# A change to a kernel

A Trainium2 kernel in raw Bass. Each change is traced through the code before it is run; then its result is given, and at the end why.

## The inputs

From the reference program:

~~~python
D_MODEL = 1024
BATCH = 1
SEQ = 256
DEPTH = 2
N_META = 16
N_A_LAYERS = DEPTH // 2
N_B_LAYERS = DEPTH - N_A_LAYERS
M_HEADS = 4
M_DV = D_MODEL // M_HEADS
M_DK = M_DV // 2
M_CHUNK = 64
GATE_CAP = 15.0
M_PROJ = 2 * M_HEADS * M_DK + 2 * D_MODEL + 2 * M_HEADS
F_HEADS = 16
F_HD = D_MODEL // F_HEADS
Q_BLOCK = 128
N_GROUPS = 4
EXP_PER_GROUP = 4
N_EXPERTS = N_GROUPS * EXP_PER_GROUP
TOP_K_IN_GROUP = 2
D_EXPERT = D_MODEL // 4
EPS = 1e-6
NEG = -1e30
kernel_name = "mlstm_fox_yoco_hmoe_trunk"
_drawn_inputs = setup_inputs
def setup_inputs(seed: int = 0) -> dict:
    key = jax.random.key(seed)
    ks = jax.random.split(key, 24)
    f32 = jnp.float32
    def nrm(k, shape, fan):
        return jax.random.normal(k, shape, f32) * (fan ** -0.5)
    def gain(k, shape):
        return 1.0 + 0.02 * jax.random.normal(k, shape, f32)
    NA, NB = N_A_LAYERS, N_B_LAYERS
    kb1, kb2 = jax.random.split(ks[4])
    m_b_gate = jnp.concatenate([
        -2.0 + 0.5 * jax.random.normal(kb1, (NA, M_HEADS), f32),
        jax.random.uniform(kb2, (NA, M_HEADS), f32, 3.0, 6.0)], axis=-1)
    return {
        "x": jax.random.normal(ks[0], (BATCH, SEQ, D_MODEL), f32),
        "meta_tokens": jax.random.normal(ks[1], (N_META, D_MODEL), f32),
        "norm_mix": gain(ks[2], (DEPTH, D_MODEL)),
        "norm_ffn": gain(ks[3], (DEPTH, D_MODEL)),
        "m_w_in": nrm(ks[5], (NA, D_MODEL, M_PROJ), D_MODEL),
        "m_b_gate": m_b_gate,
        "m_g_out": gain(ks[6], (NA, M_HEADS, M_DV)),
        "m_w_out": nrm(ks[7], (NA, D_MODEL, D_MODEL), D_MODEL),
        "kv_norm": gain(ks[8], (D_MODEL,)),
        "kv_w": nrm(ks[9], (D_MODEL, 2 * D_MODEL + F_HEADS), D_MODEL),
        "kv_b_f": jax.random.uniform(ks[10], (F_HEADS,), f32, 1.0, 6.0),
        "k_norm": gain(ks[11], (F_HD,)),
        "f_w_q": nrm(ks[12], (NB, D_MODEL, D_MODEL), D_MODEL),
        "f_q_norm": gain(ks[13], (NB, F_HD)),
        "f_w_o": nrm(ks[14], (NB, D_MODEL, D_MODEL), D_MODEL),
        "moe_w_group": nrm(ks[15], (DEPTH, D_MODEL, N_GROUPS), D_MODEL),
        "moe_b_group": 0.01 * jax.random.normal(ks[16], (DEPTH, N_GROUPS), f32),
        "moe_w_router": nrm(ks[17], (DEPTH, D_MODEL, N_EXPERTS), D_MODEL),
        "moe_b_router": 0.01 * jax.random.normal(ks[18], (DEPTH, N_EXPERTS), f32),
        "moe_w_gate": nrm(ks[19], (DEPTH, N_EXPERTS, D_MODEL, D_EXPERT), D_MODEL),
        "moe_w_up": nrm(ks[20], (DEPTH, N_EXPERTS, D_MODEL, D_EXPERT), D_MODEL),
        "moe_w_down": nrm(ks[21], (DEPTH, N_EXPERTS, D_EXPERT, D_MODEL), D_EXPERT),
    }
def setup_inputs(seed=0):
    import zlib
    import numpy as np
    out = dict(_drawn_inputs(seed))
    spreads = {}
    factors = {'kv_norm': 5.565, 'k_norm': 4.201, 'f_q_norm': 7.382}
    for name, (base, spread) in spreads.items():
        noise = np.random.default_rng([zlib.crc32(name.encode()), seed]).standard_normal(out[name].shape)
        drawn = base * np.exp(spread * noise) if base else spread * noise
        out[name] = __import__('jax').numpy.asarray(drawn.astype(out[name].dtype))
    for name, factor in factors.items():
        out[name] = (out[name] * factor).astype(out[name].dtype)
    return out
~~~

## The kernel

This version passes the check below. Parts that the changes do not touch are left out, as marked.

~~~python
import concourse.bass as bass
from concourse import mybir
from contextlib import ExitStack
F32 = mybir.dt.float32
BF16 = mybir.dt.bfloat16
I32 = mybir.dt.int32
ALU = mybir.AluOpType
ACT = mybir.ActivationFunctionType
AX = mybir.AxisListType
P = 128
D = 1024
KB = D // P
# ... lines 13 to 18 left out
MH, MDK, MDV = 4, 128, 256
GATE_CAP = 15.0
FH, FHD = 16, 64
NE, NG, EPG = 16, 4, 4
FE = 256
CAP = 64
OVF = (NT + CAP - 1) // CAP - 1
XROWS = 2 * NT + (OVF + 1) * CAP
HALF = D // 2
# ... lines 28 to 30 left out
GRP = RING // EU
def build(nc, io, out):
    ctx = ExitStack()
    with ctx:
# ... lines 35 to 37 left out
        def sem(name):
            if name not in sems:
                sems[name] = ctx.enter_context(nc.semaphore(name))
            return sems[name]
        ring = sb("ring", [P, RING, KB * UC])
        h = sb("h", [P, 3, D])
        xr = sb("xr", [P, 3, D])
        xT = sb("xT", [P, KB, NT])
        qk_area = sb("qk_area", [P, 2, KB * NT])
        qT = qk_area[:, 0, :].rearrange("p (j t) -> p j t", t=NT)
        kT = qk_area[:, 1, :].rearrange("p (j t) -> p j t", t=NT)
        xg = [qk_area[:, 0, b * HALF:(b + 1) * HALF] for b in range(GRP)]
        ye = [qk_area[:, 1, b * HALF:(b + 1) * HALF] for b in range(GRP)]
        gate_area = sb("gate_area", [P, FH * NT])
        sgoT = gate_area[:, 0:KB * NT].rearrange("p (j t) -> p j t", t=NT)
        cspB = gate_area[:, :].rearrange("p (h t) -> p h t", t=NT)
        xgT = [gate_area[:, i * 512:(i + 1) * 512].rearrange("p (q s) -> p q s", s=CAP) for i in (0, 1)]
# ... lines 55 to 62 left out
        big = sb("big", [P, 6 * D])
        hn = big[:, 0:3 * D].rearrange("p (t d) -> p t d", t=3)
        xqT = big[:, 0:KB * SEQ].rearrange("p (j t) -> p j t", t=SEQ)
        v0 = big[:, 3 * D:6 * D].rearrange("p (t h e) -> p t h e", t=3, h=MH)
        v1 = big[:, 3 * D:6 * D].rearrange("p (t d) -> p t d", t=3)
        gat = big[:, :].rearrange("p (t c d) -> p t c d", t=3, c=2)
        ox = big[:, 0:HALF]
        oy = big[:, HALF:D]
        oxT = big[:, D:D + 512].rearrange("p (q s) -> p q s", s=CAP)
        osg, oarow, oactT = [big[:, D + 512 + i * P:D + 512 + (i + 1) * P] for i in range(3)]
# ... lines 73 to 87 left out
        gains = sb("gains", [P, 5, KB])
        gains_x = sb("gains_x", [P, 2, KB])
        g_out = sb("g_out", [P, KB])
        gk = sb("gk", [P, 1])
        gq = sb("gq", [P, 1])
        w_gates = sb("w_gates", [P, KB, 2 * MH])
        b_gates = sb("b_gates", [P, 2 * MH])
        w_f = sb("w_f", [P, KB, FH])
        b_f = sb("b_f", [P, FH])
        w_rt = sb("w_rt", [P, 2, KB, NG + NE])
        b_rt = sb("b_rt", [P, 2, NG + NE])
        ss = sb("ss", [P, 3])
        rs = sb("rs", [P, 3])
        zg = sb("zg", [P, 3, FH])
        zg2 = sb("zg2", [P, 3, FH])
        zg3 = sb("zg3", [P, 3, FH])
        xr_flat = xr[:, :, :].rearrange("p t d -> p (t d)")
        row_li, row_sp, row_csp, row_c, row_M, row_m, onesrow = [
            xr_flat[0:n_, D + i * NT:D + (i + 1) * NT] for i, n_ in enumerate((MH, FH, FH, MH, MH, MH, FH))]
# ... lines 107 to 111 left out
        sums = sb("sums", [P, 2, FH])
        rsums = sb("rsums", [P, 2, FH])
        nmax = sb("nmax", [P, 2, FH])
        lg = sb("lg", [P, 3, NG + NE])
# ... lines 116 to 118 left out
        og = sb("og", [P, 3, NG])
# ... lines 120 to 139 left out
        xs = [nc.dram_tensor(f"xs{l}", [XROWS, D], F32, kind="Internal").ap() for l in (0, 1)]
        ys = [nc.dram_tensor(f"ys{l}", [XROWS, D], F32, kind="Internal").ap() for l in (0, 1)]
        cs_dram = nc.dram_tensor("cs_dram", [FH, NT], F32, kind="Internal").ap()
        PH = {"q0": 8, "k0": 8 // 2, "v0": 8, "o0": 8, "out0": 8, "k1": 8, "v1": 8, "q1": 8, "out1": 8}
        PH["q0"] = PH["k0"] = 4
        PHASES = ["q0", "k0", "v0", "o0", "out0", "k1", "v1", "q1", "out1"]
        U_FIRST, u = {}, 0
        for ph in PHASES:
# ... lines 148 to 152 left out
        w_in, kv_w = io["m_w_in"][0], io["kv_w"]
        SRC = {"q0": (w_in, 0, "(p k) c -> p k c"), "k0": (w_in, 512, "(p k) c -> p k c"),
               "v0": (w_in, 1024, "(p k) c -> p k c"), "o0": (w_in, 2048, "(p k) c -> p k c"),
               "out0": (io["m_w_out"][0], 0, "(k p) c -> p k c"), "k1": (kv_w, 0, "(p k) c -> p k c"),
               "v1": (kv_w, D, "(p k) c -> p k c"), "q1": (io["f_w_q"][0], 0, "(p k) c -> p k c"),
               "out1": (io["f_w_o"][0], 0, "(k p) c -> p k c")}
        def unit(s):
            return ring[:, s % RING, :].rearrange("p (k c) -> p k c", c=UC)
        def unit_down(s):
            return ring[:, s % RING, :].rearrange("p (j d) -> p j d", d=D)
# ... lines 163 to 167 left out
        ORDER = {"proj": PHASES, "tr": TR}
# ... lines 169 to 181 left out
        def _(sp):
            def projection_is_through(old):
                for ph in PHASES:
                    if U_FIRST[ph] <= old < U_FIRST[ph] + PH[ph] // 2:
                        sp.wait_ge(*done("proj", ph, 2 * (old - U_FIRST[ph] + 1)))
            def load_units(ph):
                w, c0, lay = SRC[ph]
                for i in range(PH[ph] // 2):
                    s = U_FIRST[ph] + i
                    old = s - RING
                    projection_is_through(old)
                    if U_MOE[0] <= old < U_FIRST["k1"]:
                        e, part = divmod(old - U_MOE[0], EU)
                        sp.wait_ge(sem("down_done0"), e + 1 if part == 2 else max(e, 1))
                    sp.dma_start(unit(s), w[:, c0 + i * UC:c0 + (i + 1) * UC].rearrange(lay, k=KB)).then_inc(arrived(s), 16)
            def load_expert(l, e, s):
                for u, w in zip(expert_units(s)[:2], (io["moe_w_gate"], io["moe_w_up"])):
                    sp.dma_start(ring[:, u % RING, :].rearrange("p (h x) -> p h x", h=2),
                                 w[l, e, :, :].rearrange("(h p j) c -> p h (j c)", h=2, p=P)).then_inc(arrived(u), 16)
            def load_down(l, e, s):
                u = expert_units(s)[2]
                sp.dma_start(unit_down(u), io["moe_w_down"][l, e, :, :].rearrange("(j p) d -> p j d", p=P)) \
                    .then_inc(arrived(u), 16)
            def load_moe(l):
                base = U_MOE[l]
                for e in range(GRP):
                    for part, u in enumerate(expert_units(base + EU * e)):
                        projection_is_through(u - RING)
                        if part == 1:
                            load_expert(l, e, base + EU * e)
                        if part == 2:
                            load_down(l, e, base + EU * e)
                with sp.Fori(1, NE // GRP) as g:
                    for j in range(GRP):
                        if j == 0:
                            sp.wait_ge(sem(f"down_done{l}"), GRP * (g - 1) + 1)
                        else:
                            sp.wait_ge(sem(f"down_done{l}"), GRP * (g - 1) + j)
                        load_expert(l, GRP * g + j, base + EU * j)
                        sp.wait_ge(sem(f"down_done{l}"), GRP * (g - 1) + j + 1)
                        load_down(l, GRP * g + j, base + EU * j)
# ... lines 223 to 229 stand in the diff
                sp.wait_ge(sem(f"gathered0_{t}"), 32)
            for ph in PHASES[5:]:
                load_units(ph)
            load_moe(1)
            for t in (0, 1):
                sp.wait_ge(sem("result_ready"), t + 1)
                sp.dma_start(out[0, t * P:(t + 1) * P, :], h[:, t, :]).then_inc(sem("out_written"), 16)
            sp.wait_ge(sem("out_written"), 32)
        @block.gpsimd
        def _(pool):
            pool.memset(ident[:, :], 0.0).then_inc(sem("pool_c"), 1)
            pool.memset(mask_st[:, :], 0.0).then_inc(sem("pool_c"), 1)
            pool.memset(mask_ts[:, :], 0.0).then_inc(sem("pool_c"), 1)
            pool.memset(upper[:, :], 1.0).then_inc(sem("pool_c"), 1)
            pool.memset(negsel[:, :, :], 0.0).then_inc(sem("pool_c"), 1)
            pool.memset(pair_ones[:, :], 1.0).then_inc(sem("pool_c"), 1)
            pool.wait_ge(sem("pool_c"), 6)
            pool.affine_select(out=ident[:, :], in_=ident[:, :], compare_op=ALU.not_equal, fill=1.0, base=0,
                               pattern=[[-1, P]], channel_multiplier=1).then_inc(sem("ident_ready"), 1)
            pool.affine_select(out=pair_ones[:, 0:64], in_=pair_ones[:, 0:64], compare_op=ALU.is_ge, fill=0.0,
                               base=63, pattern=[[0, 64]], channel_multiplier=-1).then_inc(sem("pool_c"), 1)
            pool.affine_select(out=pair_ones[:, 64:P], in_=pair_ones[:, 64:P], compare_op=ALU.is_ge, fill=0.0,
# ... lines 252 to 258 left out
            pool.affine_select(out=negsel[:, :, :], in_=negsel[:, :, :], compare_op=ALU.not_equal, fill=-1.0,
                               base=0, pattern=[[-1, MH], [0, P]], channel_multiplier=1).then_inc(sem("pool_c"), 1)
            pool.memset(onesb[:, :], 1.0).then_inc(sem("pool_c"), 1)
            pool.memset(onescol[:, :], 1.0).then_inc(sem("pool_c"), 1)
            pool.wait_ge(sem("pool_c"), 14)
            pool.iota(scratch_i[:, 0:EPG], pattern=[[-1, EPG]], base=EPG, channel_multiplier=0) \
                .then_inc(sem("pool_c"), 1)
            pool.wait_ge(sem("pool_c"), 15)
            pool.tensor_copy(rev[:, :], scratch_i[:, 0:EPG]).then_inc(sem("consts_ready"), 1)
            for l, nt in ((0, NT), (1, SEQ)):
                for rows in (xs[l], ys[l]):
                    pool.dma_start(rows[2 * nt:2 * nt + CAP, :], io["x"][0, 0:CAP, :]).then_inc(sem("slack_written"), 16)
            def moe(l):
                tiles = TILES[:3 - l]
                nscat = 2 * len(tiles)
                pool.wait_ge(sem(f"idx_ready{l}"), 1)
                for t, rows, _ in tiles:
                    for c in (0, 1):
                        pool.indirect_dma_start(
                            out=xs[l], out_offset=bass.IndirectOffsetOnAxis(ap=idx[0:rows, c, t:t + 1], axis=0),
                            in_=xr[0:rows, t, :], in_offset=None).then_inc(sem(f"scattered{l}"), 16)
                pool.wait_ge(sem("slack_written"), 64)
                pool.wait_ge(sem(f"scattered{l}"), 16 * nscat)
# ... lines 282 to 291 stand in the diff
                        before_i = pool.value_load(tbl[0:1, bass.ds(TBL_OVF + i, 1)], min_val=0, max_val=NE * OVF)
                        with pool.Fori(1, OVF + 1) as tt:
                            k = before_i + tt
                            with pool.If(n > CAP * tt):
                                first = pool.value_load(tbl[0:1, bass.ds(i, 1)], min_val=0, max_val=2 * NT)
                                for half in (0, 1):
                                    pool.dma_start(ox[CAP * half:CAP * (half + 1), :],
                                                   xs[l][bass.ds(first + CAP * tt, CAP), HALF * half:HALF * (half + 1)]) \
                                        .then_inc(sem(f"ox_in{l}"), 16)
                                pool.wait_ge(sem(f"ovf_dve{l}"), 4 * k)
                                alone(pool)
                                for half in (0, 1):
                                    pool.dma_start(ys[l][bass.ds(first + CAP * tt, CAP), HALF * half:HALF * (half + 1)],
                                                   oy[CAP * half:CAP * (half + 1), :]) \
                                        .then_inc(sem(f"oy_written{l}"), 16)
                                pool.wait_ge(sem(f"oy_written{l}"), 32 * k)
                                alone(pool)
# ... lines 309 to 319 stand in the diff
                        load_x(s, i + GRP)
                    overflow(i)
                    if y:
                        write_y((s - 1) % GRP, i - 1, first_one)
                for b in range(GRP):
                    load_x(b, b)
                for i in range(GRP):
                    turn(i, i, y=i >= 1, first_one=i == 1)
                with pool.Fori(1, NE // GRP - 1) as g:
                    for s in range(GRP):
                        turn(GRP * g + s, s)
# ... lines 331 to 337 stand in the diff
                            out=gat[0:rows, t, c, :], out_offset=None, in_=ys[l][0:2 * NT + CAP if l == 0 else 2 * SEQ + CAP, :],
                            in_offset=bass.IndirectOffsetOnAxis(ap=idx[0:rows, c, t:t + 1], axis=0)) \
                            .then_inc(sem(f"gathered{l}_{t}"), 16)
            moe(0)
            pool.wait_ge(sem("csp1_ready"), 1)
            pool.dma_start(cs_dram, row_csp[:, :]).then_inc(sem("cs_out"), 16)
            pool.wait_ge(sem("cs_out"), 16)
            pool.dma_start(cspB, cs_dram.partition_broadcast(P)).then_inc(sem("cspB_ready"), 16)
            moe(1)
        @block.scalar
        def _(act):
            chain = [0]
            def link(ins):
# ... lines 351 to 388 stand in the diff
                        act.wait_ge(*tile_ready(t))
                    ins = act.activation(gate_area[0:rows, t * D:(t + 1) * D], h[0:rows, t, :], ACT.Square,
                                         accum_out=ss[0:rows, t:t + 1])
                link(ins)
                link(act.activation(rs[:, :], ss[:, :], ACT.Ln, bias=eps_col[:, :], scale=1.0 / D))
                act.activation(rs[:, :], rs[:, :], ACT.Exp, scale=-0.5).then_inc(sem(f"rs_{name}"), 1)
            def norm_evac(ph, g, n=NT):
                for j in range(1, KB, 2):
                    act.wait_ge(*done("tr", ph, j + 1))
                    act.activation(xT[:, j, 0:n], bank[3][:, 0:n], ACT.Copy, scale=gains[:, g, j:j + 1]) \
                        .then_inc(sem("tr_read1"), 1)
            def load_exp_ln():
                act.preload_act_table_set("natural_log_exp_and_others")
            load_exp_ln()
            act.wait_ge(sem("init_ready"), 1)
            inverse_rms("norm0", TILES, lambda t: (sem(f"x_loaded{t}"), 16))
            act.wait_ge(sem("small_loaded"), 16 * 7)
            norm_evac("norm0", 0)
            act.wait_ge(sem("gate_z"), 1)
            act.activation(zg2[:, :, 0:8], zg[:, :, 0:8], ACT.Exp, scale=2.0 / GATE_CAP).then_inc(sem("gate_e"), 1)
            act.wait_ge(sem("gate_g"), 1)
            link(act.activation(zg2[:, :, 4:8], zg[:, :, 4:8], ACT.Exp, scale=-1.0))
            act.activation(zg[:, :, 4:8], zg2[:, :, 4:8], ACT.Ln, bias=1.0).then_inc(sem("gate_sp"), 1)
# ... lines 412 to 441 left out
            for hd in range(MH):
                act.wait_ge(sem("num_done"), hd + 1)
                for t, rows, _ in TILES:
# ... lines 445 to 448 left out
                for t, rows, _ in TILES:
                    dump = (colT[0][:, 0:MDV], colT[1][:, 0:MDV], xr_flat[0:META, 2 * D:2 * D + MDV])[t]
# ... lines 451 to 464 left out
            def moe(l):
# ... lines 466 to 469 left out
                norm_evac(f"ffn{l}", 1 if l == 0 else 4, NT if l == 0 else SEQ)
                act.wait_ge(sem(f"gl_sub{l}"), 1)
                act.activation(t4b[:, :, :], t4[:, :, :], ACT.Exp).then_inc(sem(f"gl_exp{l}"), 1)
                act.wait_ge(sem(f"v_sub{l}"), 1)
                act.activation(ex[:, :, :], dn[:, :, :], ACT.Exp).then_inc(sem(f"v_exp{l}"), 1)
                act.preload_act_table(ACT.Silu)
                act.wait_ge(sem(f"tbl_ready{l}"), 1)
                def overflow(i):
                    n = act.value_load(tbl[0:1, bass.ds(TBL_CNT + i, 1)], min_val=0, max_val=NT)
                    with act.If(n > CAP):
                        before_i = act.value_load(tbl[0:1, bass.ds(TBL_OVF + i, 1)], min_val=0, max_val=NE * OVF)
                        with act.Fori(1, OVF + 1) as tt:
                            k = before_i + tt
                            with act.If(n > CAP * tt):
                                act.wait_ge(sem(f"ovf_pe{l}"), 4 * k - 2)
                                act.activation(osg, bank[7][:, 0:128], ACT.Silu).then_inc(sem(f"ovf_act{l}"), 1)
                                act.wait_ge(sem(f"ovf_act{l}"), k)
                                alone(act)
                def turn(i, s, experts=True, y=True, wait_buf=True):
                    if experts:
                        act.wait_ge(sem(f"gu_done{l}"), i + 1)
                        act.activation(sg[s % 2], bank[1 + s % 2][:, 0:P], ACT.Silu).then_inc(sem(f"silu_done{l}"), 1)
# ... lines 492 to 498 stand in the diff
                for i in range(GRP):
                    turn(i, i, y=i >= 1, wait_buf=False)
                with act.Fori(1, NE // GRP) as g:
                    for s in range(GRP):
                        turn(GRP * g + s, s)
                turn(NE, 0, experts=False)
            moe(0)
            load_exp_ln()
            inverse_rms("norm1", TILES, lambda t: (sem("combined0"), t + 1))
            for j in range(1, KB, 2):
                act.wait_ge(*done("tr", "norm1", j + 1))
                act.activation(xT[:, j, :], bank[3][:, 0:NT], ACT.Copy, scale=gains[:, 2, j:j + 1])
                act.activation(xqT[:, j, :], bank[3][:, META:NT], ACT.Copy, scale=gains[:, 3, j:j + 1]) \
                    .then_inc(sem("tr_read1"), 1)
            act.wait_ge(sem("f_abs"), 1)
            link(act.activation(zg2[:, :, :], zg2[:, :, :], ACT.Exp, scale=-1.0))
            act.activation(zg2[:, :, :], zg2[:, :, :], ACT.Ln, bias=1.0).then_inc(sem("f_ln"), 1)
            def head_norm(ph, n):
                for j in range(8):
                    act.wait_ge(*done("proj", ph, j + 1))
                    if j >= 2:
                        act.wait_ge(sem(f"hn_done_{ph}"), j - 1)
# ... lines 521 to 531 left out
            for u in range(2 * FH):
# ... lines 533 to 542 left out
            pt_evac(2 * FH - 1)
# ... lines 544 to 546 left out
        def _(dve):
# ... lines 548 to 565 left out
            def scale_rows(name, tiles):
                dve.wait_ge(sem(f"rs_{name}"), 1)
                for t, rows, _ in tiles:
                    dve.tensor_scalar(xr[0:rows, t, :], h[0:rows, t, :], rs[0:rows, t:t + 1], None, ALU.mult) \
                        .then_inc(sem(f"xr_{name}"), 1)
            def norm_evac(ph, g, n=NT):
                for j in range(0, KB, 2):
                    dve.wait_ge(*done("tr", ph, j + 1))
                    dve.tensor_scalar(xT[:, j, 0:n], bank[2][:, 0:n], gains[:, g, j:j + 1], None, ALU.mult) \
                        .then_inc(sem("tr_read0"), 1)
            scale_rows("norm0", TILES)
            dve.wait_ge(sem("small_loaded"), 16 * 7)
            norm_evac("norm0", 0)
            dve.wait_ge(sem("gate_mm"), 1)
            for t, rows, _ in TILES:
                ins = dve.tensor_tensor(zg[0:rows, t, 0:8], bank[4][0:rows, t * 8:t * 8 + 8], b_gates[0:rows, :],
# ... lines 582 to 602 left out
            for t, rows, _ in TILES:
# ... lines 604 to 630 left out
            for hd in range(MH):
# ... lines 632 to 640 left out
                for t, rows, _ in TILES:
# ... lines 642 to 653 left out
            for t, rows, _ in TILES:
# ... lines 655 to 659 left out
            dve.wait_ge(sem("small2_loaded"), 16 * 19)
            for j in range(8):
                dve.wait_ge(*done("tr", "ht0", j + 1))
                dve.scalar_tensor_tensor(xT[:, j, :], bank[2 + j % 2][:, 0:NT], g_out[:, j:j + 1], sgoT[:, j, :],
# ... lines 664 to 676 left out
            def route(l):
# ... lines 678 to 681 left out
                for t, rows, _ in tiles:
                    ins = dve.tensor_tensor(lg[0:rows, t, :], bank[4][0:rows, t * 20:t * 20 + 20], b_rt[0:rows, l, :],
# ... lines 684 to 692 left out
                gl = lg[:, :, 0:NG]
# ... lines 694 to 700 left out
                el = lg[:, :, NG:NG + NE].rearrange("p t (g j) -> p t g j", g=NG)
                t16v = t16[:, :, :].rearrange("p t (g j) -> p t g j", g=NG)
                full = [P, 3, NG, EPG]
# ... lines 704 to 713 left out
                for c in (0, 1):
                    link(dve.tensor_tensor(e12[:, c, :, :].rearrange("p t (g j) -> p t g j", g=NG), ogb,
# ... lines 716 to 727 left out
                for t, rows, _ in tiles:
# ... lines 729 to 737 left out
                link(dve.tensor_scalar(novf[:, :], cnt[0:1, :], float(CAP), None, ALU.is_gt))
                for tt in range(2, OVF + 1):
                    link(dve.scalar_tensor_tensor(novf[:, :], cnt[0:1, :], float(CAP * tt), novf[:, :], ALU.is_gt,
# ... lines 741 to 745 left out
            def moe(l):
                route(l)
                tiles = TILES[:3 - l]
                gb = gains_x[:, l, :].unsqueeze(2).to_broadcast([P, KB, CAP])
                def blocks(b):
                    return bank[b][:, :].rearrange("p (q s) -> p q s", s=CAP)
                def overflow(i):
                    n = dve.value_load(tbl[0:1, bass.ds(TBL_CNT + i, 1)], min_val=0, max_val=NT)
                    with dve.If(n > CAP):
                        before_i = dve.value_load(tbl[0:1, bass.ds(TBL_OVF + i, 1)], min_val=0, max_val=NE * OVF)
                        with dve.Fori(1, OVF + 1) as tt:
                            k = before_i + tt
                            with dve.If(n > CAP * tt):
# ... lines 759 to 775 left out
                def turn(i, s, first=False, last=False):
                    if not first or s >= 1:
                        if not first or s >= 3:
# ... lines 779 to 782 left out
                    if not first or s >= 2:
# ... lines 784 to 789 left out
                for i in range(GRP):
                    turn(i, i, first=True)
# ... lines 792 to 798 left out
                for t, rows, _ in tiles:
                    dve.wait_ge(sem(f"gathered{l}_{t}"), 32)
# ... lines 801 to 809 left out
            for j in range(0, KB, 2):
                dve.wait_ge(*done("tr", "norm1", j + 1))
                dve.tensor_scalar(xT[:, j, :], bank[2][:, 0:NT], gains[:, 2, j:j + 1], None, ALU.mult)
                dve.tensor_scalar(xqT[:, j, :], bank[2][:, META:NT], gains[:, 3, j:j + 1], None, ALU.mult) \
                    .then_inc(sem("tr_read0"), 1)
            dve.wait_ge(sem("f_mm"), 1)
            for t, rows, _ in TILES:
                ins = dve.tensor_tensor(zg[0:rows, t, :], bank[4][0:rows, t * FH:(t + 1) * FH], b_f[0:rows, :], ALU.add)
# ... lines 818 to 825 left out
            link(dve.tensor_copy(row_sp[:, :], bank[6][0:FH, 0:NT]))
            dve.tensor_tensor_scan(row_csp[:, :], onesrow[:, :], row_sp[:, :], 0.0, ALU.mult, ALU.add) \
                .then_inc(sem("csp1_ready"), 1)
            dve.tensor_scalar(gq[:, :], gq[:, :], FHD ** -0.5, None, ALU.mult).then_inc(sem("gq_scaled"), 1)
# ... lines 830 to 835 left out
            head_norm("k1", kT, gk, NT)
            dve.wait_ge(sem("hn_done_k1"), 8)
            col_evac(1, NT)
            head_norm("q1", qT, gq, SEQ)
            dve.wait_ge(sem("cspB_ready"), 16)
            for u in range(2 * FH):
# ... lines 842 to 851 left out
            pt_evac(2 * FH - 2)
            dve.wait_ge(sem("prob_ready"), 2 * FH)
            link(dve.reciprocal(rsums[:, :, :], sums[:, :, :]))
            dve.wait_ge(sem("pv_done"), 2 * FH)
            for qt in (0, 1):
                for half in (0, 1):
                    ins = dve.tensor_tensor(
                        hn[:, qt, half * 512:half * 512 + 512].rearrange("p (h e) -> p h e", e=FHD),
                        bank[2 * qt + half][:, :].rearrange("p (h e) -> p h e", e=FHD),
                        rsums[:, qt, 8 * half:8 * half + 8].unsqueeze(2).to_broadcast([P, 8, FHD]), ALU.mult)
# ... lines 862 to 868 left out
        def _(pe):
            def project(ph, j, x, n, u_base=None):
# ... lines 871 to 875 left out
                for k in range(KB):
                    ins = pe.matmul(bank[j % 2][:, 0:n], w[:, k, (j % 2) * P:(j % 2) * P + P], x[:, k, 0:n],
                                    start=(k == 0), stop=(k == KB - 1))
                ins.then_inc(sem("proj_done"), 1)
            def norm_tr(ph, n):
# ... lines 881 to 883 left out
                for t, _, _ in tiles:
                    pe.wait_ge(sem(f"xr_{name}"), t + 1)
                for k in range(KB):
                    wait_bank(pe, "tr", ph, k)
                    for t, rows, c0 in tiles:
                        ins = pe.transpose(bank[2 + k % 2][:, c0 - off:c0 - off + rows], xr[0:rows, t, k:D:KB],
# ... lines 890 to 905 left out
            def small_mm(w, width, ready, tiles, off=0):
                for t, rows, c0 in tiles:
                    for k in range(KB):
                        ins = pe.matmul(bank[4][0:rows, t * width:(t + 1) * width],
                                        xT[:, k, c0 - off:c0 - off + rows], w[:, k, :], start=(k == 0),
                                        stop=(k == KB - 1))
# ... lines 912 to 916 left out
            small_mm(w_gates, 8, "gate_mm", TILES)
# ... lines 918 to 958 left out
            for hd in range(MH):
# ... lines 960 to 968 left out
                for t, rows, _ in TILES:
                    for rhs_cols, rhs in ((slice(0, MDV), None), (slice(MDV, MDV + 1), onescol)):
                        for n_, (c, kr, st) in enumerate(srcs[t]):
# ... lines 972 to 988 left out
            def moe(l):
# ... lines 990 to 996 left out
                if l == 0:
                    pe.wait_ge(sem("small2_loaded"), 16 * 19)
                small_mm(w_rt[:, l, :, :], NG + NE, f"router_mm{l}", tiles, off)
# ... lines 1000 to 1002 left out
                jobs = [(t, rows, [(q, onesb) for q in range(t)] + [(t, upper)]) for t, rows, _ in tiles]
                for t, rows, terms in jobs + [(3, P, [(q, onesb) for q in range(nt)])]:
                    for m, (q, lhs) in enumerate(terms):
# ... lines 1006 to 1010 left out
                def to_cols(b, src):
                    for j in range(4):
                        ins = pe.transpose(bank[b][:, j * P:(j + 1) * P], src[:, j:HALF:4], ident[:, :])
                    return ins
                def gate_up(b, u, x):
                    for q in range(KB):
                        j, hh = divmod(q, 2)
                        for f in (0, 1):
                            c = (4 * hh + j) * UC + f * P
                            ins = pe.matmul(bank[b][CAP * f:CAP * (f + 1), 0:2 * P], x[:, q, :],
                                            ring[:, u % RING:u % RING + 2, c:c + P], start=(q == 0), stop=(q == KB - 1))
                    return ins
                def down(b, u, a):
                    w = unit_down(u)
                    for f in (0, 1):
                        for half in (0, 1):
                            ins = pe.matmul(bank[b][CAP * half:CAP * (half + 1), :], a[:, CAP * f:CAP * (f + 1)],
                                            w[:, f, HALF * half:HALF * (half + 1)], start=(f == 0), stop=(f == 1))
                    return ins
                def overflow(i, u_gate, u_down, turns):
                    n_ = pe.value_load(tbl[0:1, bass.ds(TBL_CNT + i, 1)], min_val=0, max_val=NT)
                    op, od = sem(f"ovf_pe{l}"), sem(f"ovf_dve{l}")
                    with pe.If(n_ > CAP):
                        pe.wait_ge(arrived(u_down), turns(u_down))
                        alone(pe)
                        before_i = pe.value_load(tbl[0:1, bass.ds(TBL_OVF + i, 1)], min_val=0, max_val=NE * OVF)
                        with pe.Fori(1, OVF + 1) as tt:
                            k = before_i + tt
                            with pe.If(n_ > CAP * tt):
# ... lines 1040 to 1050 left out
                                down(7, u_down, oactT).then_inc(op, 1)
                                pe.wait_ge(od, 4 * k)
                                alone(pe)
                def act_tr(i, s, first=False):
                    pe.wait_ge(sem(f"act_ready{l}"), i)
                    if not first or s >= 3:
                        pe.wait_ge(sem(f"at_read{l}"), i - 2)
                    alone(pe)
                    pe.transpose(bank[5 + (s + 1) % 2][:, 0:P], arow[(s + 1) % 2], ident[:, :]) \
                        .then_inc(sem(f"at_done{l}"), 1)
                def turns(g, u):
                    return 16 * (g + u // RING + 1)
                def down_of(i, g, s, first=False):
                    u = expert_units(base + EU * ((s - 1) % GRP))[2]
                    pe.wait_ge(arrived(u), turns(g, u) - (16 if s == 0 else 0))
                    pe.wait_ge(sem(f"at_read{l}"), i)
                    if not first or s >= 3:
                        pe.wait_ge(sem(f"y_read{l}"), i - 2)
                    alone(pe)
                    down(3 + (s + 1) % 2, u, actT[(s + 1) % 2]).then_inc(sem(f"down_done{l}"), 1)
                def turn(i, g, s, first=False, last=False):
                    if not first or s >= 1:
                        act_tr(i, s, first)
# ... lines 1074 to 1080 stand in the diff
                    pe.wait_ge(arrived(u_gate), turns(g, u_gate))
                    pe.wait_ge(arrived(u_up), turns(g, u_up))
                    alone(pe)
                    gate_up(1 + s % 2, u_gate, xgT[s % 2]).then_inc(sem(f"gu_done{l}"), 1)
# ... lines 1085 to 1091 stand in the diff
                with pe.Fori(1, NE // GRP - 1) as g:
                    for s in range(GRP):
                        turn(GRP * g + s, g, s)
                for i in range(NE - GRP, NE):
                    turn(i, NE // GRP - 1, i % GRP, last=i == NE - 1)
                act_tr(NE, 0)
                down_of(NE, NE // GRP, 0)
                pe.wait_ge(sem(f"y_read{l}"), NE)
            moe(0)
            norm_tr("norm1", NT)
            for b in (0, 1):
                pe.wait_ge(*read("tr", "norm1", b, 4))
            small_mm(w_f, FH, "f_mm", TILES)
            def head_norm(ph, x, n):
                for j in range(9):
                    if j < 8:
                        project(ph, j, x, n)
                    if j >= 1:
                        i = j - 1
                        pe.wait_ge(*read("proj", ph, i % 2, i // 2 + 1))
                        if i >= 2:
                            pe.wait_ge(sem(f"rstd_{ph}"), i - 1)
                        pe.matmul(bank[4 + i % 2][:, 0:n], pair_ones[:, :], sq[i % 2][:, 0:n], start=True, stop=True) \
                            .then_inc(sem(f"ssq_done_{ph}"), 1)
                    if ph == "k1" and j == 0:
                        pe.wait_ge(sem("f_sp"), 1)
                        for t, rows, c0 in TILES:
                            ins = pe.transpose(bank[6][0:FH, c0:c0 + rows], zg[0:rows, t, :], ident[0:rows, 0:rows])
# ... lines 1120 to 1131 left out
            NU = 2 * FH
# ... lines 1133 to 1138 left out
                b = bank[4 + u % 2]
                pe.matmul(b[:, 0:nk], qT[ph, hd // 2, qt * P:(qt + 1) * P], kT[ph, hd // 2, 0:nk], start=True,
                          stop=True)
                pe.matmul(b[:, nk - P:nk], identb[:, :], mask_ts[:, :], start=False, stop=True,
                          skip_group_check=True).then_inc(sem("qk_done"), 1)
            def key_tiles(qt):
                return [(2, META, 0)] + [(t, P, META + P * t) for t in range(qt + 1)]
            def probs_tr(u):
                hd, qt = divmod(u, 2)
                pe.wait_ge(sem("prob_ready"), u + 1)
                if u >= 2:
                    pe.wait_ge(sem(f"pt_read{qt}"), hd)
                for t, rows, c0 in key_tiles(qt):
                    ins = pe.transpose(bank[6 + u % 2][0:rows, t * P:(t + 1) * P], prb[u % 2][:, c0:c0 + rows],
                                       ident[:, :])
                ins.then_inc(sem("pt_done"), 1)
            def pv(u):
                hd, qt = divmod(u, 2)
                pe.wait_ge(sem(f"pt_read{qt}"), hd + 1)
                tl = key_tiles(qt)
                o = bank[2 * qt + hd // 8][:, (hd % 8) * FHD:(hd % 8 + 1) * FHD]
                for m, (t, rows, _) in enumerate(tl):
                    ins = pe.matmul(o, ptb[u % 2][0:rows, t, :], v1[0:rows, t, hd * FHD:(hd + 1) * FHD],
# ... lines 1162 to 1174 stand in the diff
                pe.wait_ge(*read("tr", "ht1", b, 4))
            for j in range(9):
                if j < 8:
                    project("out1", j, xT, SEQ)
                if j >= 1:
                    col_tr("add1", "out1", j - 1, TILES[:2], META)
            moe(1)
_INS = ["x", "meta_tokens", "norm_mix", "norm_ffn", "m_w_in", "m_b_gate", "m_g_out", "m_w_out", "kv_norm", "kv_w",
        "kv_b_f", "k_norm", "f_w_q", "f_q_norm", "f_w_o", "moe_w_group", "moe_b_group", "moe_w_router",
        "moe_b_router", "moe_w_gate", "moe_w_up", "moe_w_down"]
def kernel(**inputs):
    import numpy as np
    import concourse.bacc as bacc
    from concourse.bass_utils import run_bass_kernel_spmd
    nc = bacc.Bacc("TRN2", target_bir_lowering=False, num_devices=1)
    arrays, io = {}, {}
    for name in _INS:
        a = np.ascontiguousarray(inputs[name])
        arrays["in_" + name] = a
        io[name] = nc.dram_tensor("in_" + name, a.shape, mybir.dt.from_np(a.dtype), kind="ExternalInput").ap()
    out = nc.dram_tensor("out_0", (1, SEQ, D), F32, kind="ExternalOutput").ap()
    build(nc, io, out)
    r = run_bass_kernel_spmd(nc, [arrays], core_ids=[0])
    return r.results[0]["out_0"]
~~~

## The check

Each version is built for the chip and then run in the instruction-level simulator with its race detector on. The run must end, and the outputs must be finite and agree with the reference within bounds. A version can fail by a data race, a semaphore race, a deadlock, NaN or inf, wrong values, a read of memory that it has not written, or a refusal by the build. The simulator fills memory that was never written with NaN and refuses most reads of bytes that still belong to an earlier tile.

## Change 1, to the kernel above

~~~diff
--- before.py
+++ after.py
@@ -223,7 +223,42 @@
             for t in (0, 1):
                 sp.dma_start(h[:, t, :], io["x"][0, t * P:(t + 1) * P, :]).then_inc(sem(f"x_loaded{t}"), 16)
             sp.dma_start(h[0:META, 2, :], io["meta_tokens"]).then_inc(sem("x_loaded2"), 16)
-            for ph in PHASES[:5]:
+            with nc.allow_non_contiguous_dma(reason="small parameter vectors"):
+                for i, g in enumerate((io["norm_mix"][0], io["norm_ffn"][0], io["kv_norm"], io["norm_mix"][1],
+                                       io["norm_ffn"][1])):
+                    sp.dma_start(gains[:, i, :], g.rearrange("(p k) -> p k", k=KB)).then_inc(sem("small_loaded"), 16)
+                sp.dma_start(w_gates[:, :, :], w_in[:, 3072:3080].rearrange("(p k) c -> p k c", k=KB)) \
+                    .then_inc(sem("small_loaded"), 16)
+                sp.dma_start(b_gates[:, :], io["m_b_gate"][0].partition_broadcast(P)) \
+                    .then_inc(sem("small_loaded"), 16)
+            for ph in PHASES[:3]:
+                load_units(ph)
+            with nc.allow_non_contiguous_dma(reason="small parameter vectors"):
+                sp.dma_start(g_out[:, :], io["m_g_out"][0].rearrange("h (j p) -> p (h j)", p=P)) \
+                    .then_inc(sem("small2_loaded"), 16)
+                for l in (0, 1):
+                    for half in (0, 1):
+                        sp.dma_start(gains_x[:, l, half:KB:2],
+                                      io["norm_ffn"][l][HALF * half:HALF * (half + 1)].rearrange("(p j) -> p j", p=P)) \
+                            .then_inc(sem("small2_loaded"), 16)
+                for half in (0, 1):
+                    sp.dma_start(gk[64 * half:64 * half + 64, :], io["k_norm"].rearrange("(p o) -> p o", o=1)) \
+                        .then_inc(sem("small2_loaded"), 16)
+                    sp.dma_start(gq[64 * half:64 * half + 64, :], io["f_q_norm"][0].rearrange("(p o) -> p o", o=1)) \
+                        .then_inc(sem("small2_loaded"), 16)
+                sp.dma_start(w_f[:, :, :], kv_w[:, 2 * D:2 * D + FH].rearrange("(p k) c -> p k c", k=KB)) \
+                    .then_inc(sem("small2_loaded"), 16)
+                sp.dma_start(b_f[:, :], io["kv_b_f"].partition_broadcast(P)).then_inc(sem("small2_loaded"), 16)
+                for l in (0, 1):
+                    sp.dma_start(w_rt[:, l, :, 0:NG], io["moe_w_group"][l].rearrange("(p k) c -> p k c", k=KB)) \
+                        .then_inc(sem("small2_loaded"), 16)
+                    sp.dma_start(w_rt[:, l, :, NG:NG + NE], io["moe_w_router"][l].rearrange("(p k) c -> p k c", k=KB)) \
+                        .then_inc(sem("small2_loaded"), 16)
+                    sp.dma_start(b_rt[:, l, 0:NG], io["moe_b_group"][l].partition_broadcast(P)) \
+                        .then_inc(sem("small2_loaded"), 16)
+                    sp.dma_start(b_rt[:, l, NG:NG + NE], io["moe_b_router"][l].partition_broadcast(P)) \
+                        .then_inc(sem("small2_loaded"), 16)
+            for ph in PHASES[3:5]:
                 load_units(ph)
             load_moe(0)
             for t in range(3):
@@ -282,10 +317,9 @@
                 pool.wait_ge(sem(f"tbl_ready{l}"), 1)
                 def load_x(b, e):
                     first = pool.value_load(tbl[0:1, bass.ds(e, 1)], min_val=0, max_val=2 * NT)
-                    for half in (0, 1):
-                        pool.dma_start(xg[b][CAP * half:CAP * (half + 1), :],
-                                       xs[l][bass.ds(first, CAP), HALF * half:HALF * (half + 1)]) \
-                            .then_inc(sem(f"x_in{l}_{b}"), 16)
+                    pool.dma_start(xg[b].rearrange("(h s) c -> h s c", h=2),
+                                   xs[l][bass.ds(first, CAP), :].rearrange("s (h c) -> h s c", h=2)) \
+                        .then_inc(sem(f"x_in{l}_{b}"), 16)
                 def overflow(i):
                     n = pool.value_load(tbl[0:1, bass.ds(TBL_CNT + i, 1)], min_val=0, max_val=NT)
                     with pool.If(n > CAP):
@@ -309,11 +343,10 @@
                 def write_y(b, e, first_one=False):
                     pool.wait_ge(sem(f"y_read{l}"), e + 1)
                     if not first_one:
-                        pool.wait_ge(sem(f"y_written{l}"), 32 * e)
+                        pool.wait_ge(sem(f"y_written{l}"), 16 * e)
                     first = pool.value_load(tbl[0:1, bass.ds(e, 1)], min_val=0, max_val=2 * NT)
-                    for half in (0, 1):
-                        pool.dma_start(ys[l][bass.ds(first, CAP), HALF * half:HALF * (half + 1)],
-                                       ye[b][CAP * half:CAP * (half + 1), :]).then_inc(sem(f"y_written{l}"), 16)
+                    pool.dma_start(ys[l][bass.ds(first, CAP), :].rearrange("s (h c) -> h s c", h=2),
+                                   ye[b].rearrange("(h s) c -> h s c", h=2)).then_inc(sem(f"y_written{l}"), 16)
                 def turn(i, s, load=True, y=True, first_one=False):
                     if load:
                         pool.wait_ge(sem(f"tx_done{l}"), i + 1)
@@ -331,7 +364,7 @@
                 for i in range(NE - GRP, NE):
                     turn(i, i % GRP, load=False)
                 write_y((NE - 1) % GRP, NE - 1)
-                pool.wait_ge(sem(f"y_written{l}"), 32 * NE)
+                pool.wait_ge(sem(f"y_written{l}"), 16 * NE)
                 for t, rows, _ in tiles:
                     for c in (0, 1):
                         pool.indirect_dma_start(
@@ -351,38 +384,6 @@
                 chain[0] += 1
                 ins.then_inc(sem("act_chain"), 1)
                 act.wait_ge(sem("act_chain"), chain[0])
-            with nc.allow_non_contiguous_dma(reason="small parameter vectors"):
-                for i, g in enumerate((io["norm_mix"][0], io["norm_ffn"][0], io["kv_norm"], io["norm_mix"][1],
-                                       io["norm_ffn"][1])):
-                    act.dma_start(gains[:, i, :], g.rearrange("(p k) -> p k", k=KB)).then_inc(sem("small_loaded"), 16)
-                act.dma_start(w_gates[:, :, :], w_in[:, 3072:3080].rearrange("(p k) c -> p k c", k=KB)) \
-                    .then_inc(sem("small_loaded"), 16)
-                act.dma_start(b_gates[:, :], io["m_b_gate"][0].partition_broadcast(P)) \
-                    .then_inc(sem("small_loaded"), 16)
-                act.dma_start(g_out[:, :], io["m_g_out"][0].rearrange("h (j p) -> p (h j)", p=P)) \
-                    .then_inc(sem("small2_loaded"), 16)
-                for l in (0, 1):
-                    for half in (0, 1):
-                        act.dma_start(gains_x[:, l, half:KB:2],
-                                      io["norm_ffn"][l][HALF * half:HALF * (half + 1)].rearrange("(p j) -> p j", p=P)) \
-                            .then_inc(sem("small2_loaded"), 16)
-                for half in (0, 1):
-                    act.dma_start(gk[64 * half:64 * half + 64, :], io["k_norm"].rearrange("(p o) -> p o", o=1)) \
-                        .then_inc(sem("small2_loaded"), 16)
-                    act.dma_start(gq[64 * half:64 * half + 64, :], io["f_q_norm"][0].rearrange("(p o) -> p o", o=1)) \
-                        .then_inc(sem("small2_loaded"), 16)
-                act.dma_start(w_f[:, :, :], kv_w[:, 2 * D:2 * D + FH].rearrange("(p k) c -> p k c", k=KB)) \
-                    .then_inc(sem("small2_loaded"), 16)
-                act.dma_start(b_f[:, :], io["kv_b_f"].partition_broadcast(P)).then_inc(sem("small2_loaded"), 16)
-                for l in (0, 1):
-                    act.dma_start(w_rt[:, l, :, 0:NG], io["moe_w_group"][l].rearrange("(p k) c -> p k c", k=KB)) \
-                        .then_inc(sem("small2_loaded"), 16)
-                    act.dma_start(w_rt[:, l, :, NG:NG + NE], io["moe_w_router"][l].rearrange("(p k) c -> p k c", k=KB)) \
-                        .then_inc(sem("small2_loaded"), 16)
-                    act.dma_start(b_rt[:, l, 0:NG], io["moe_b_group"][l].partition_broadcast(P)) \
-                        .then_inc(sem("small2_loaded"), 16)
-                    act.dma_start(b_rt[:, l, NG:NG + NE], io["moe_b_router"][l].partition_broadcast(P)) \
-                        .then_inc(sem("small2_loaded"), 16)
             def inverse_rms(name, tiles, tile_ready=None):
                 for t, rows, _ in tiles:
                     if tile_ready:
@@ -492,7 +493,7 @@
                         overflow(i)
                     if y:
                         if wait_buf:
-                            act.wait_ge(sem(f"y_written{l}"), 32 * (i - 3))
+                            act.wait_ge(sem(f"y_written{l}"), 16 * (i - 3))
                         act.wait_ge(sem(f"down_done{l}"), i)
                         act.activation(ye[(s - 1) % GRP], bank[3 + (s + 1) % 2][:, :], ACT.Copy) \
                             .then_inc(sem(f"y_read{l}"), 1)
@@ -1074,7 +1075,7 @@
                     pe.wait_ge(sem(f"xT_read{l}"), i + 1)
                     if not last:
                         b = (s + 1) % GRP
-                        pe.wait_ge(sem(f"x_in{l}_{b}"), 32 * (g + 1 + (s + 1) // GRP))
+                        pe.wait_ge(sem(f"x_in{l}_{b}"), 16 * (g + 1 + (s + 1) // GRP))
                         alone(pe)
                         to_cols(0, xg[b]).then_inc(sem(f"tx_done{l}"), 1)
                     u_gate, u_up, u_down = expert_units(base + EU * s)
@@ -1085,7 +1086,7 @@
                     overflow(i, u_gate, u_down, lambda u: turns(g, u))
                     if not first or s >= 1:
                         down_of(i, g, s, first)
-                pe.wait_ge(sem(f"x_in{l}_0"), 32)
+                pe.wait_ge(sem(f"x_in{l}_0"), 16)
                 to_cols(0, xg[0]).then_inc(sem(f"tx_done{l}"), 1)
                 for i in range(GRP):
                     turn(i, 0, i, first=True)
@@ -1162,13 +1163,13 @@
                                     start=(m == 0), stop=(m == len(tl) - 1))
                 ins.then_inc(sem("pv_done"), 1)
             pe.wait_ge(sem("identb_ready"), 1)
-            for u in range(NU + 3):
+            for u in range(NU + 4):
                 if u < NU:
                     qk(u)
-                if 1 <= u <= NU:
-                    probs_tr(u - 1)
-                if u >= 3:
-                    pv(u - 3)
+                if 2 <= u < NU + 2:
+                    probs_tr(u - 2)
+                if u >= 4:
+                    pv(u - 4)
             pe.wait_ge(sem("o_ready"), 1)
             row_tr("ht1", TILES[:2], META)
             for b in (0, 1):
~~~

### Trace

1. Hunks in diff order.
   - SP: seven `small_loaded` transfers go before `PHASES[:3]`, and nineteen `small2_loaded` transfers go between `PHASES[:3]` and `PHASES[3:5]`.
   - Pool `load_x`: two DMAs into `xg[b]` become one with `"(h s) c -> h s c"`; `x_in{l}_{b}` rises by 16 per load.
   - Pool `write_y`: two DMAs from `ye[b]` become one; waits on `y_written{l}` become `16 * e`.
   - Pool tail: the wait becomes `16 * NE`.
   - Act: the block of 26 small DMAs is removed.
   - Act `turn`: the wait becomes `16 * (i - 3)`.
   - PE: the `x_in` waits become `16 * (g + 1 + (s + 1) // GRP)` and `16`.
   - PE attention: `probs_tr` lags `qk` by 2 instead of 1, and `pv` lags by 4 instead of 3. Banks 4 to 7, `prb`, `ptb` and banks 0 to 3 are involved.

2. Small-parameter counts. `small_loaded` gets 5 gains, `w_gates` and `b_gates`: 7, against `16 * 7`. `small2_loaded` gets `g_out` 1, `gains_x` 4, `gk`/`gq` 4, `w_f` 1, `b_f` 1 and router 2 × 4 = 8: 19, against `16 * 19`. Destinations and sources are the same as in the removed lines, and `allow_non_contiguous_dma` wraps both groups. Both waits ask for the full total, so no partial completion can meet them. The counts close.

3. Can moving the transfers to SP close a cycle? The seven come after the `x` loads, with no wait in front. `PHASES[:3]` is q0, k0, v0: `PH // 2` gives 2 + 2 + 4 = 8 units. The expert schedule has EU = 3 parts. `turn` at s >= 3, inside a group of GRP that divides 16, makes a GRP of 4 and a ring of 12 natural, though the RING line is left out. With that ring, `old = s - RING` is negative for the first 8 units and `projection_is_through` waits on nothing. Even a smaller ring would wait only on earlier projections. Those need `small_loaded`, not `small2_loaded`. The printed users of the second group are DVE before `ht0` and PE in `moe(0)`, both after v0's projection. No cycle is printed.

4. Did Act rely on issuing those DMAs itself? Its first gains read sits behind `act.wait_ge(sem("small_loaded"), 16 * 7)`. The Trainium skill says the issuing engine does not order completion; only the full semaphore count does. Removing the block removes no wait. Its neighbours, the definition of `link` and `inverse_rms`, do not touch the parameters.

5. Merged x load, shapes. `xs[l][ds(first, CAP), :]` is [64, 1024]; `"s (h c) -> h s c"` gives [2, 64, 512]. `xg[b]` is [128, 512]; `"(h s) c -> h s c"` gives [2, 64, 512]. Element (h, s, c) goes from row first+s, column 512h+c to partition 64h+s, column c. The old pair put `HALF * half` columns in partitions `CAP * half` onward: the same map under flat indexing. All 128 partitions are written, so nothing is left as NaN.

6. Is that SBUF pattern legal? Dim 0 steps 64 partitions and dim 1 steps one. The skill page "DMA: Bandwidth & Descriptors" warns that a non-leading dim stepping whole partitions builds and runs on the chip but mis-addresses, since the partition is taken from dim 0. Read that way, s = 63 would lie 63 tensor rows further along the same partition, far past the tensor. The page calls this a silicon measurement and says such a kernel builds. The check runs in a simulator. The SBUF page describes the access pattern's own flat `partition * row + element` indexing as reading such a step as a move to another partition. Here that lands exactly right, and the two leading dims even collapse to one of 128 partitions. Whether the simulator follows the chip is not stated. This stays the open risk for wrong values.

7. Merged write. The DRAM side [2, 64, 512] names each element once: column halves are disjoint and rows are distinct. The source is `ye[b]` with the same split. First trip: e = 0, `first_one` true, no wait. Next e = 1 waits 16, the full count of write 0. At e = 15 the wait is 240 = 15 × 16, and the tail waits 16 × 16 = 256. Successive writes, which may overlap in ys when a count is below 64, remain serial.

8. Act's reuse of `ye`. At i = 5, buffer (s-1)%GRP = 0 held expert 0's y; the wait is 16 × 2 = 32, so writes 0 and 1 are complete. At i = 16 it waits 208 = 13 writes; buffer 3 is reused by expert 15, and expert 11 was write 11. For i = 5, expert 4 reuses buffer 0 and needs write 0. It closes. Because each write waits for all before it, only one write is in flight and the count names definite writes.

9. PE's `x_in` waits. Initially `load_x(b, b)` brings each buffer to 16. The preamble waits 16 on buffer 0. Turn g = 0, s = 0: buffer 1, 16. Turn g = 0, s = 3: buffer 0, 16 × (0 + 1 + 1) = 32, the second load. Turn g = 3, s = 2: buffer 3, 64, the fourth and last. The g = 3, s = 3 turn is last and skips the wait. Could two loads of one buffer be in flight? `load_x(s, i + GRP)` follows `tx_done{l}` at i + 1, and PE got there only after the previous load's full count. No mixed count arises. `ox_in` and `oy_written` still use paired DMAs and 32 per block, so their `32 * k` stays right.

10. Attention, PE order. NU = 32. Trip 0: qk(0). Trip 1: qk(1). Trip 2: qk(2), probs_tr(0). Trip 4: qk(4), probs_tr(2), pv(0). Trip 31: qk(31), probs_tr(29), pv(27). Trips 32 and 33: probs_tr(30) and (31), pv(28) and (29). Trips 34 and 35: pv(30), pv(31). All 32 of each run, so `pv_done` reaches 32.

11. Does the skew block on a bank? probs_tr(2) writes bank 6 and waits `pt_read0` ≥ 1, the evacuation of unit 0. That needs probs_tr(0) from trip 2. pv(0) at trip 4 waits the same value. An evacuation of unit v into `ptb[v % 2]` needs pv(v - 2); it was issued after probs_tr(v) before and still is, in the same trip. qk(2) overwrites bank 4 and needs the scores of unit 0 to be consumed, which does not need probs_tr(0). The printed waits form no cycle.

12. Does `prb` reuse depend on the old order? Formerly probs_tr(u - 2) stood in front of qk(u); now it stands behind it, so `qk_done` ≥ u + 1 no longer implies that `prb[u % 2]` has been read. A consumer needs `pt_done` ≥ u - 1 itself. PE reaches probs_tr(u - 2) straight after qk(u), so such a wait would not block. The deciding lines, 533 to 542 and 842 to 851, are left out, so this is neither shown as a fault nor closed. PE increments `pt_done` after every transpose group, which serves the evacuations in any case.

13. Weighing. All counts, shapes and loop ends agree. The riskiest new access is the partition-split DMA of `xg` and `ye`; flat indexing carries it to the same bytes, with `x_in` 16 × (g + 1 + …) closing its read, while the skill's chip rule would give wrong values. Second is `prb` reuse under the deeper skew, a possible race only. No printed line fails for certain, so the forecast is a pass with real doubt.

Verdict before the run: it passes the check (chance of passing: 60 in 100).

### Result

The version was refused by the build.

~~~text
AssertionError: Cannot rearrange SBTensorHandle or PSumTensorHandle across different partitions
  line 273, in build: @block.gpsimd
  line 374, in _: moe(0)
  line 358, in moe: load_x(b, b)
  line 320, in load_x: pool.dma_start(xg[b].rearrange("(h s) c -> h s c", h=2),
~~~

## Trying a fix

The message refuses a rearrange of an SBUF handle across partitions. Its line 320 is the new `load_x`, reached from `load_x(b, b)` at line 358 and `moe(0)` at line 374. `xg[b]` has 128 partitions, and `"(h s) c -> h s c"` splits them into 2 × 64. Step 6 doubted this pattern on the chip but expected it to build. `write_y` has the same split on `ye[b]`. A repair must keep dim 0 as the only partition step. The DRAM side cannot merge h and s instead: h steps 512 elements, s steps 1024, and 64 × 1024 is not 512. Two DMAs over 64 partitions each express the required map, so both pairs return, and every `x_in` and `y_written` wait returns to 32 per expert. The moved small loads and the attention skew stay.

~~~diff
--- before.py
+++ after.py
@@ -318,7 +318,8 @@
                 def load_x(b, e):
                     first = pool.value_load(tbl[0:1, bass.ds(e, 1)], min_val=0, max_val=2 * NT)
-                    pool.dma_start(xg[b].rearrange("(h s) c -> h s c", h=2),
-                                   xs[l][bass.ds(first, CAP), :].rearrange("s (h c) -> h s c", h=2)) \
-                        .then_inc(sem(f"x_in{l}_{b}"), 16)
+                    for half in (0, 1):
+                        pool.dma_start(xg[b][CAP * half:CAP * (half + 1), :],
+                                       xs[l][bass.ds(first, CAP), HALF * half:HALF * (half + 1)]) \
+                            .then_inc(sem(f"x_in{l}_{b}"), 16)
                 def overflow(i):
                     n = pool.value_load(tbl[0:1, bass.ds(TBL_CNT + i, 1)], min_val=0, max_val=NT)
@@ -344,8 +345,9 @@
                     pool.wait_ge(sem(f"y_read{l}"), e + 1)
                     if not first_one:
-                        pool.wait_ge(sem(f"y_written{l}"), 16 * e)
+                        pool.wait_ge(sem(f"y_written{l}"), 32 * e)
                     first = pool.value_load(tbl[0:1, bass.ds(e, 1)], min_val=0, max_val=2 * NT)
-                    pool.dma_start(ys[l][bass.ds(first, CAP), :].rearrange("s (h c) -> h s c", h=2),
-                                   ye[b].rearrange("(h s) c -> h s c", h=2)).then_inc(sem(f"y_written{l}"), 16)
+                    for half in (0, 1):
+                        pool.dma_start(ys[l][bass.ds(first, CAP), HALF * half:HALF * (half + 1)],
+                                       ye[b][CAP * half:CAP * (half + 1), :]).then_inc(sem(f"y_written{l}"), 16)
                 def turn(i, s, load=True, y=True, first_one=False):
                     if load:
@@ -365,5 +367,5 @@
                     turn(i, i % GRP, load=False)
                 write_y((NE - 1) % GRP, NE - 1)
-                pool.wait_ge(sem(f"y_written{l}"), 16 * NE)
+                pool.wait_ge(sem(f"y_written{l}"), 32 * NE)
                 for t, rows, _ in tiles:
                     for c in (0, 1):
@@ -494,5 +496,5 @@
                     if y:
                         if wait_buf:
-                            act.wait_ge(sem(f"y_written{l}"), 16 * (i - 3))
+                            act.wait_ge(sem(f"y_written{l}"), 32 * (i - 3))
                         act.wait_ge(sem(f"down_done{l}"), i)
                         act.activation(ye[(s - 1) % GRP], bank[3 + (s + 1) % 2][:, :], ACT.Copy) \
@@ -1076,5 +1078,5 @@
                     if not last:
                         b = (s + 1) % GRP
-                        pe.wait_ge(sem(f"x_in{l}_{b}"), 16 * (g + 1 + (s + 1) // GRP))
+                        pe.wait_ge(sem(f"x_in{l}_{b}"), 32 * (g + 1 + (s + 1) // GRP))
                         alone(pe)
                         to_cols(0, xg[b]).then_inc(sem(f"tx_done{l}"), 1)
@@ -1087,5 +1089,5 @@
                     if not first or s >= 1:
                         down_of(i, g, s, first)
-                pe.wait_ge(sem(f"x_in{l}_0"), 16)
+                pe.wait_ge(sem(f"x_in{l}_0"), 32)
                 to_cols(0, xg[0]).then_inc(sem(f"tx_done{l}"), 1)
                 for i in range(GRP):
~~~

No SBUF operand of these transfers is split across partitions any more, so the refusal goes. Two increments of 16 per load and per write match all waits of 32, as in the passing kernel. The refusal could have hidden a second fault: with `probs_tr` two units behind `qk`, the reuse of `prb` may race if the left-out consumer lines rely on `qk_done` alone. The moved small loads close by count. A pass is more likely than not. Chance of passing: 62 in 100.

The patched version passed the check.

The run confirms that the refusal is gone. It also passes the moved loads and the attention skew, though only together and not on a chip. The patch cures the fault but gives up the merging of both DMA pairs. That was not shown to be needed: ruling out a merged h and s on the DRAM side leaves untried a whole `xg[b]` or `ye[b]` against a three-dimensional DRAM view.

## Why change 1 failed

The rule that decides the case comes from the builder: a `rearrange` of an operand on an `SBTensorHandle` or `PSumTensorHandle` may not split its partition dimension, and it is refused when the view is formed, before any DMA is issued. The SBUF page of the Trainium skill gives the matching principle, that partitions come from dim 0 alone. Before the change, plain slices such as `CAP * half:CAP * (half + 1)` kept each half's partitions in dim 0.

On a chip. The build refuses this version, so no program exists and nothing reaches a chip.

The trace in hindsight. Step 6 went wrong. It asked "Is that SBUF pattern legal?", quoted the right warning, and then kept only an "open risk for wrong values", leaning on the claim that flat indexing "lands exactly right". It never treated refusal at the call as a possible outcome. The printed code had a sign: the SBUF rearranges of the passing kernel that are shown leave `p` whole, as in `"p (j t) -> p j t"`, and split rows only on DRAM tensors, while the old `load_x` did the halves as two DMAs. The page's remark that such a view builds describes its own measured cases, not this builder's `rearrange`.

Step 5 found the map of elements correct, which says nothing of legality. Step 13 ranked the operand as the riskiest yet forecast a pass; its "No printed line fails for certain" was false. Step 7 took "the same split" of `ye[b]` without asking whether the builder would form it. Step 3 gave too short a list of the printed users of the second group: the DVE also reads `b_rt`, `gains_x`, `b_f`, `gk` and `gq`, and PE reads `w_f`. These reads come later too, so its conclusion that no cycle is printed stands. The counts in steps 2 and 7 to 10 are correct. The doubt of step 12 about `prb` did not show as a fault: the patched version keeps the deeper skew and passed.

To carry over. When two DMAs over partition halves are merged into one, check that no `rearrange` on the SBUF operand splits its partition dimension; the split belongs on the DRAM side, with the SBUF operand left whole.
